# A change to a kernel

A Trainium2 kernel in raw Bass. Each change is traced through the code before it is run; then its result is given, and at the end why.

## The inputs

From the reference program:

~~~python
D_MODEL = 1024
BATCH = 1
SEQ = 256
DEPTH = 1
HEAD_DIM = 64
RWKV_HEADS = D_MODEL // HEAD_DIM
RWKV_WIDTH = RWKV_HEADS * HEAD_DIM
DECAY_LORA = 64
AAA_LORA = 64
GATE_LORA = 160
RWKV_COLS = 3 * RWKV_WIDTH + DECAY_LORA + AAA_LORA + GATE_LORA
GN_EPS = 64e-5
ATTN_PAIRS = ((128, 1), (512, 4), (2048, 16))
ATTN_GROUPS = 3
ATTN_HEADS_PER_GROUP = 4
ATTN_HEADS = ATTN_GROUPS * ATTN_HEADS_PER_GROUP
ATTN_WIDTH = ATTN_HEADS * HEAD_DIM
N_BRANCHES = 2
IN_COLS = RWKV_COLS + 3 * ATTN_WIDTH + N_BRANCHES * D_MODEL
D_FF = 2816
RMS_EPS = 1e-6
NEG_INF = -1e30
DEPTH_2 = 2
CTX_LEN = 256
GRID_W = 64
NORM_EPS = 1e-6
ML_HEADS = 4
ML_DK = 256
ML_DV = 256
ML_W = ML_HEADS * ML_DV
ML_CHUNK = 128
DA_HEADS = 8
DA_DH = 64
DA_DV = 2 * DA_DH
DA_QK_W = DA_HEADS * 2 * DA_DH
DA_V_W = DA_HEADS * DA_DV
Q_BLOCK = 128
ROPE_BASE = 10000.0
FN_GROUPS = 4
FN_GC = 256
FN_W = FN_GROUPS * FN_GC
N_BRANCH = 3
D_FF_2 = -(-8 * D_MODEL // (3 * 256)) * 256
D_IN = sum(IN_SPLITS)
def setup_inputs(seed=0):
    out = dict(first_inputs(seed))
    for name, value in second_inputs(seed + 1).items():
        if name != "x":
            out[name + "_2"] = value
    return out
def setup_inputs(seed=0):
    import zlib
    import numpy as np
    out = dict(_drawn_inputs(seed))
    spreads = {}
    factors = {'b_gate': 4.469,
     'rwkv_w2': 8.0,
     'rwkv_a0': 5.036,
     'rwkv_k_k': 2.939,
     'rwkv_ln_b': 8.0,
     'attn_q_norm': 8.0,
     'attn_k_norm': 8.0,
     'norm_g_2': 5.396,
     'ml_head_g_2': 8.0,
     'da_lam_2': 3.852,
     'da_head_g_2': 8.0,
     'final_g_2': 2.789}
    for name, (base, spread) in spreads.items():
        noise = np.random.default_rng([zlib.crc32(name.encode()), seed]).standard_normal(out[name].shape)
        drawn = base * np.exp(spread * noise) if base else spread * noise
        out[name] = __import__('jax').numpy.asarray(drawn.astype(out[name].dtype))
    for name, factor in factors.items():
        out[name] = (out[name] * factor).astype(out[name].dtype)
    return out
~~~

## The kernel

This version passes the check below. Parts that the changes do not touch are left out, as marked.

~~~python
import math
from contextlib import ExitStack
import concourse.bass as bass
from concourse import mybir
F32 = mybir.dt.float32
ALU = mybir.AluOpType
ACT = mybir.ActivationFunctionType
AX = mybir.AxisListType
P = 128
D = 1024
KT = D // P
T = 256
FF = 2816
FT = FF // P
SLOTS = 3
SLAB = 32 * P
# ... lines 17 to 24 left out
    def add(name, slabs, done, act, dve, down=False):
# ... lines 26 to 45 left out
    for la in range(2):
# ... lines 47 to 65 left out
        self.act_end = act0 + slabs * act
# ... lines 67 to 83 left out
ST, ORDER = make_stages()
# ... lines 85 to 99 left out
class Tally:
# ... lines 101 to 103 left out
    def at(self, name):
# ... lines 105 to 109 left out
    def wait(self, name, k=1):
        self.n[name] = self.n.get(name, 0) + k
        self.eng.wait_ge(self.sems[name], self.at(name))
    def step(self, ins):
        ins.then_inc(self.sems[self.own], 1)
        self.wait(self.own)
    def out(self, ins, name):
        ins.then_inc(self.sems[name], 1)
        self.wait(name)
# ... lines 119 to 129 left out
PCOL = {}
# ... lines 131 to 135 left out
    for la in range(2):
# ... lines 137 to 147 left out
C2 = {"ml": 0, "dft_t": 1792, "dft_c": 2816, "cos": 3840, "sin": 4096, "perm": 4352}
C2_N = 4480
CHUNK_WORDS = 2560
def program(nc, x_in, ctx_in, wide_in, down_in, par_in, const_in, const1_in, const2_in, out, dbg=None):
    with ExitStack() as ctx:
        sem_names = [
            "landed0", "landed1", "landed2", "loads", "block2_free", "consts2", "out_done",
            "tile_done", "act_out", "dve_out", "silu_ready",
            "act_steps", "dve_steps",
            "squares_ready", "sums_ready", "means_ready", "roots_ready", "h_ready", "x_ready",
            "shift_staged", "shift_done", "lora_ready", "rwkv_in_ready", "rwkv_mid",
# ... lines 159 to 165 stand in the diff
        def sb(name, n):
            return ctx.enter_context(nc.sbuf_tensor(name, [P, n], F32))
        ring = sb("weights", SLOTS * SLAB)
        par = sb("params", NPAR)
        com = sb("common", C_COMMON)
        C = sb("masks", max(C2_N, C1_N + CHUNK_WORDS))
        X = sb("x_T", KT * 2 * T)
        H = sb("h_T", KT * 2 * T)
        G = sb("merged_T", KT * 2 * T)
        A = sb("arena", 20480)
# ... lines 176 to 179 left out
        bank = [ctx.enter_context(nc.psum_tensor(f"bank{b}", [P, 512], F32)) for b in range(8)]
        ident, ones, pair = com[:, 0:128], com[:, 128:256], com[:, 256:384]
        def pc(name, k=0, n=1):
            base = PCOL[name][0]
# ... lines 184 to 191 left out
        X2, H2, G2 = tiles(X, 0, KT, 2 * T), tiles(H, 0, KT, 2 * T), tiles(G, 0, KT, 2 * T)
        HALF = KT * T
        def wtile(st, j, q, n=P):
            base = st.slot(j) * SLAB + q * P
# ... lines 196 to 203 left out
        lam = small[:, 256:260]
        stat = small[:, 260:400]
# ... lines 206 to 210 left out
        def ml_keys(d, q):
            if q < 2:
                own = list(range(0, q + 1)) if d == 0 else list(range(q, 2))
                return own + [2, 3]
            return list(range(2, q + 1)) if d == 0 else list(range(q, 4))
        def token_outputs_back(t, transpose, base, qtiles, nf):
            y = tiles(A, base, 4, D)
            t.wait("dve_for_pe")
            for k in range(nf):
                if k >= 4:
                    t.wait("dve_for_pe")
                for q in range(qtiles):
                    last = transpose(bank[4 + k % 4][:, q * P:(q + 1) * P], y[:, q, k * P:(k + 1) * P])
                last.then_inc(S["pe_for_dve"], 1)
            t.wait("dve_for_pe", 4)
# ... lines 226 to 229 left out
        ROWS_NCM = A[:, 18448:18960]
        ROWS_EM = A[:, 18960:19472]
        ROWS_1 = A[:, 19472:19984]
        ML_COLS = A[:, 19984:20048].rearrange("p (n c d h) -> p n c d h", n=2, c=4, d=2)
        small_c = cond[:, :].rearrange("p (k s) -> p k s", k=KT)
        lam_in = small[:, 16:18]
        Y_ML = 12304
# ... lines 237 to 242 stand in the diff
        @block.sync
        def _(sp):
# ... lines 245 to 247 left out
            sp.dma_start(C[:, 0:C1_N], const1_in).then_inc(S["loads"], 16)
            for n, st in enumerate(ORDER):
                if st.name == "l0_ml_q":
                    sp.wait_ge(S["block2_free"], 1)
                    sp.dma_start(C[:, 0:C2_N], const2_in).then_inc(S["consts2"], 16)
                    sp.dma_start(H2[:, :, T:], ctx_in).then_inc(S["consts2"], 16)
                def load(j, i, st=st):
                    if st.slab0 + j >= SLOTS:
                        sp.wait_ge(S["tile_done"], used_by(st.slab0 + j - SLOTS) + i * SLOTS * st.done)
                    src = (wide_in, st.wide0) if st.words == SLAB else (down_in, st.down0)
                    base = st.slot(j) * SLAB
                    k = src[1] + j + i * SLOTS
                    view = src[0][bass.ds(k, 1)].rearrange("a p n -> (a p) n")
                    sp.dma_start(ring[:, base:base + st.words], view).then_inc(S[f"landed{st.slot(j)}"], 16)
                over_slabs(sp, st.slabs, load, SLOTS)
        @block.tensor
        def _(pe):
            t = Tally(pe, S, None)
            mm = nc.tensor.matmul
            def matmul(out, lhsT, rhs, start=True, stop=True):
                return mm(out, lhsT, rhs, start=start, stop=stop, skip_group_check=True)
            def transpose(out, in_):
                return nc.tensor.transpose(out, in_, ident[0:in_.shape[0], 0:in_.shape[0]])
            def enter(st):
                if st.act0:
                    pe.wait_ge(S["act_out"], st.act0)
# ... lines 274 to 277 left out
            def project(st, rhs, n, kt=KT, drains=None):
                enter(st)
                def body(j, i):
                    arrived(st, j, i)
                    for c in range(4):
                        if j >= 1:
                            name, pos = drains[c]
                            per = st.act if name == "act_out" else st.dve
                            base = st.act0 if name == "act_out" else st.dve0
                            pe.wait_ge(S[name], base + per * (j - 1) + pos + 1 + i * (SLOTS * per))
                        for k in range(kt):
                            last = matmul(bank[c][:, 0:n], wtile(st, j, c * kt + k), rhs(k), start=k == 0, stop=k == kt - 1)
                        last.then_inc(S["tile_done"], 1)
                over_slabs(pe, st.slabs, body, 1)
            by_act = [("act_out", c) for c in range(4)]
            by_dve = [("dve_out", c) for c in range(4)]
            by_pairs = [("dve_out", c % 2) for c in range(4)]
            def project_tokens(st, lhs, n_tok, width, groups=4):
                enter(st)
                for j in range(st.slabs):
                    arrived(st, j)
                    for q in range(n_tok):
                        if j >= 1:
                            name = "act_out" if st.act else "dve_out"
                            base, per = (st.act0, st.act) if st.act else (st.dve0, st.dve)
                            pe.wait_ge(S[name], base + per * (j - 1) + q + 1)
                        for k in range(KT):
                            last = matmul(bank[q][:, 0:width], lhs(k, q), wtile(st, j, 0, KT * width)[:, k * width:(k + 1) * width],
                                          start=k == 0, stop=k == KT - 1)
                        last.then_inc(S["tile_done"], 1)
# ... lines 308 to 326 left out
                    last.then_inc(S["tile_done"], 1)
# ... lines 328 to 346 left out
                last.then_inc(S["tile_done"], 1)
# ... lines 348 to 366 left out
                    last.then_inc(S["tile_done"], 1)
# ... lines 368 to 395 left out
                    last.then_inc(S["tile_done"], 1)
# ... lines 397 to 482 left out
            t.wait("dve_for_pe")
# ... lines 484 to 487 left out
            last.then_inc(S["pe_for_dve"], 1)
# ... lines 489 to 491 left out
            project(ST["dil_qk"], lambda k: H1[:, k], T, drains=by_act)
            project_tokens(ST["dil_v"], lambda k, q: H1[:, k, q * P:(q + 1) * P], 2, 384)
            for half in range(2):
                if half == 0:
                    t.wait("act_for_pe")
                else:
                    t.wait("dve_for_pe")
                for b in range(3):
                    src = A[:, 7680 + (3 * half + b) * 512:7680 + (3 * half + b + 1) * 512]
                    last = matmul(bank[4 + b][:, :], pair, src)
                last.then_inc(S["pe_for_dve"], 1)
            t.wait("dve_for_pe")
            y1 = tiles(A, 13824, 2, 768)
            def dil_scores(h):
                if h >= 2:
                    t.wait("probs_in")
                rows = slice(64 * (h % 2), 64 * (h % 2) + 64)
# ... lines 509 to 522 stand in the diff
                for q in range(2):
                    for k in range(2):
# ... lines 525 to 535 stand in the diff
            for q in range(2):
                for b in range(2):
                    for c in range(3):
                        last = transpose(bank[4 + 2 * q + b][:, c * P:(c + 1) * P], y1[:, q, (3 * b + c) * P:(3 * b + c + 1) * P])
            last.then_inc(S["pe_for_dve"], 1)
            merge("dil", H1, tiles(A, 0, 6, T), T, kt=6)
            pe.wait_ge(S["dve_out"], ST["mix_out"].dve0)
            t.wait("dve_for_pe")
            project(ST["mix_out"], lambda k: G1[:, k], T, drains=by_dve)
# ... lines 545 to 547 left out
            for la in range(2):
                nq = 2 * T if la == 0 else T
                p = f"l{la}_"
                qtiles = nq // P
# ... lines 552 to 565 stand in the diff
                        last = transpose(bank[5 + n][:, c * P:(c + 1) * P], rows_gi_em(n)[:, c * P:(c + 1) * P])
                last.then_inc(S["pe_for_dve"], 1)
# ... lines 568 to 612 stand in the diff
                def keys_of(q):
                    return (0, 4) if q < 2 else (2, 4)
                def da_scores(n):
                    h, q = units[n]
                    k0, k1 = keys_of(q)
                    if n >= 2:
                        t.wait("probs_in")
                    for m in range(2):
# ... lines 621 to 647 stand in the diff
                merge(p + "da", H2, tiles(A, 0, KT, 2 * T), nq)
                project_tokens(ST[p + "fn"], lambda k, q: H2[:, k, q * P:(q + 1) * P], qtiles, 512)
                pe.wait_ge(S["act_out"], ST[p + "fn"].act_end)
# ... lines 651 to 676 left out
                t.wait("dve_for_pe")
                project(ST[p + "out"], lambda k: G2[:, k, 0:nq], nq, drains=by_dve)
# ... lines 679 to 682 left out
        def _(act):
            t = Tally(act, S, "act_steps")
            af = nc.scalar.activation
            def tiles_of(st, body):
                def one(j, i):
                    for c in range(st.act):
                        act.wait_ge(S["tile_done"], st.done0 + st.done * j + c + 1 + i * (SLOTS * st.done))
                        ins = body(c, j, i)
                        ins.then_inc(S["act_out"], 1)
                        act.wait_ge(S["act_out"], st.act0 + st.act * j + c + 1 + i * (SLOTS * st.act))
                over_slabs(act, st.slabs, one, 0)
# ... lines 694 to 700 left out
            def ffn(name, width):
                st = ST[name + "_up"]
                base = silu_count[0]
# ... lines 704 to 706 left out
                        act.wait_ge(S["tile_done"], st.done0 + 4 * j + c + 1 + i * (4 * SLOTS))
# ... lines 708 to 712 left out
            def merge(name, width, bias=None, gates_at=16384):
                gt = tiles(A, gates_at, 4, 2 * T)
                for half in range(2):
                    st = ST[f"{name}_gate{half}"]
                    act.wait_ge(S["dve_out"], st.dve0)
                    tiles_of(st, lambda c, j, i: af(gt[:, c, 0:width], bank[c][:, 0:width], ACT.Sigmoid,
                                                    bias=pc(bias[0], bias[1] + 4 * half + c) if bias else 0.0))
# ... lines 720 to 730 left out
                        act.wait_ge(S["tile_done"], st.done0 + st.done * j + c + 1)
# ... lines 732 to 741 left out
            for q in range(24):
                j, c = q // 3, q % 3
                act.wait_ge(S["tile_done"], st.done0 + q + 1)
                src = bank[q % 4][:, 0:T]
# ... lines 746 to 752 left out
            act.wait_ge(S["act_out"], st.act_end)
            t.wait("dve_for_act")
# ... lines 755 to 761 left out
            t.wait("dve_for_act")
            t.out(af(slot(sBH), slot(sL), ACT.Exp), "act_for_dve")
            t.wait("dve_for_act")
            t.out(af(slot(sKH), slot(sL), ACT.Exp, scale=-1.0), "act_for_dve")
            t.wait("dve_for_act")
# ... lines 767 to 774 left out
                act.wait_ge(S["tile_done"], ada_st.done0 + j + 1 + i * SLOTS)
# ... lines 776 to 786 left out
            t.wait("dve_for_act")
# ... lines 788 to 792 left out
            for j in range(3):
                for c in range(4):
                    act.wait_ge(S["tile_done"], st.done0 + 4 * j + c + 1)
                    af(qk[:, 4 * j + c], bank[c][:, 0:T], ACT.Copy).then_inc(S["act_out"], 1)
            act.wait_ge(S["act_out"], st.act_end)
            t.out(af(A[:, 7680:10752], A[:, 3072:6144], ACT.Square), "act_for_pe")
# ... lines 799 to 813 stand in the diff
            merge("dil", T, bias=("b_gate", 8))
            norm(X1, T)
            ffn("ffn2", T)
            for la in range(2):
                nq = 2 * T if la == 0 else T
                qtiles = nq // P
                p = f"l{la}_"
                t.wait("pe_for_act")
                t.out(af(lam[:, 0:2], bank[5][:, 0:2], ACT.Exp), "act_for_dve")
# ... lines 823 to 833 stand in the diff
                t.step(af(ROWS_L, ROWS_L, ACT.Exp, scale=-1.0))
# ... lines 835 to 846 stand in the diff
                t.out(af(stat[:, 16:32], stat[:, 0:16], ACT.Sqrt), "act_for_dve")
                o_gate = tiles(A, 4096, KT, 2 * T)
                tiles_of(ST[p + "ml_o"], lambda c, j, i: af(o_gate[:, 4 * j + c, 0:nq], bank[c][:, 0:nq], ACT.Sigmoid))
                merge(p + "ml", nq)
                act.wait_ge(S["dve_out"], ST[p + "da_q"].dve0)
                tiles_of(ST[p + "da_q"], lambda c, j, i: af(qT[:, 4 * j + c, 0:nq], bank[c][:, 0:nq], ACT.Copy))
# ... lines 853 to 869 stand in the diff
                t.out(af(stat[:, 64:96], stat[:, 32:64], ACT.Sqrt), "act_for_dve")
                merge(p + "da", nq)
# ... lines 872 to 889 left out
            t.wait("dve_for_act")
# ... lines 891 to 893 left out
        def _(dve):
            t = Tally(dve, S, "dve_steps")
            tt, ts, stt = nc.vector.tensor_tensor, nc.vector.tensor_scalar, nc.vector.scalar_tensor_tensor
            mul, add, sub = ALU.mult, ALU.add, ALU.subtract
            def tiles_of(st, body, cs=(0, 1, 2, 3)):
                def one(j, i):
                    for n, c in enumerate(cs):
                        dve.wait_ge(S["tile_done"], st.done0 + st.done * j + c + 1 + i * (SLOTS * st.done))
                        ins = body(n, j, i)
                        ins.then_inc(S["dve_out"], 1)
                        dve.wait_ge(S["dve_out"], st.dve0 + st.dve * j + n + 1 + i * (SLOTS * st.dve))
                over_slabs(dve, st.slabs, one, 0)
# ... lines 906 to 931 left out
            def ffn(name, x, width, gate=None):
                st = ST[name + "_up"]
                base = silu_count[0]
                tmp = tiles(A, FT * 2 * T, 2, width)
                def one(j, i):
                    for c in range(2):
                        dve.wait_ge(S["tile_done"], st.done0 + 4 * j + 2 + c + 1 + i * (4 * SLOTS))
                        dve.wait_ge(S["silu_ready"], base + 2 * j + c + 1 + i * (2 * SLOTS))
                        dst = A[:, bass.ds((2 * j + c) * width + i * (2 * SLOTS * width), width)]
# ... lines 941 to 946 left out
                    dve.wait_ge(S["tile_done"], st.done0 + j + 1)
# ... lines 948 to 964 left out
                        dve.wait_ge(S["tile_done"], st.done0 + c + 1)
# ... lines 966 to 972 left out
            def say(name):
                t.out(nc.vector.memset(stat[0:1, 139:140], 0.0), name)
# ... lines 975 to 1021 left out
            t.out(nc.vector.tensor_copy(d3, e_last), "dve_for_act")
# ... lines 1023 to 1059 left out
            with dve.Fori(0, NCH // 2) as i:
              t.loop(i, {"gram_psum": 2, "gram_ready": 2, "tok_ready": 2, "pow_psum": 14, "pow_ready": 14, "scan_psum": 2,
                         "u_ready": 2, "o_psum": 2, "s_ready": 2, "chunk_free": 2, "dve_steps": 28, "ada_psum": 3, "ada_free": 3})
              for half in range(2):
# ... lines 1064 to 1096 left out
                for g in range(2):
                    t.step(tt(om, bank[2 + g][:, :], head, mul))
                    t.step(nc.vector.tensor_reduce(slot(sL)[:, bass.ds(i * (2 * P) + half * P + g * 64, 64)], om.rearrange("p (h n) -> p n h", h=8),
                                                   axis=AX.X, op=add))
# ... lines 1101 to 1116 left out
            t.wait("act_for_dve")
            t.step(nc.vector.reciprocal(root, root))
            t.out(tt(o3, o3, bc(root, 2, 64), mul), "dve_for_pe")
            t.wait("pe_for_dve")
# ... lines 1121 to 1130 left out
            for j in range(2):
                for q in range(2):
                    dve.wait_ge(S["tile_done"], st.done0 + 2 * j + q + 1)
                    copy(v1[:, q, j * 384:(j + 1) * 384], bank[q][:, 0:384]).then_inc(S["dve_out"], 1)
            dve.wait_ge(S["dve_out"], st.dve_end)
            for half in range(2):
                t.wait("pe_for_dve")
                for b in range(3):
                    dst = A[:, 15360 + b * 512:15360 + (b + 1) * 512]
# ... lines 1140 to 1146 left out
                t.wait("act_for_dve")
                rs = A[:, 15360:16896]
                t.step(nc.vector.reciprocal(rs, rs))
                qkf = A[:, 3072 + half * 1536:3072 + (half + 1) * 1536]
# ... lines 1151 to 1173 stand in the diff
            t.step(nc.vector.tensor_reduce(mx, lse.rearrange("p (g u) -> p u g", g=3), axis=AX.X, op=ALU.max))
            t.out(tt(lse.rearrange("p (g u) -> p g u", g=3), lse.rearrange("p (g u) -> p g u", g=3), bc(mx, 1, 3), sub), "dve_for_act")
            t.wait("act_for_dve")
            t.step(nc.vector.tensor_reduce(mx, lse.rearrange("p (g u) -> p u g", g=3), axis=AX.X, op=add))
# ... lines 1178 to 1187 left out
            t.wait("pe_for_dve")
# ... lines 1189 to 1205 left out
            for la in range(2):
                nq = 2 * T if la == 0 else T
                qtiles = nq // P
# ... lines 1209 to 1215 left out
                t.wait("act_for_dve")
# ... lines 1217 to 1226 left out
                v2 = A[:, 8192:8192 + 4 * 1028].rearrange("p (s n) -> p s n", n=257)
# ... lines 1228 to 1231 left out
                t.wait("act_for_dve")
# ... lines 1233 to 1250 left out
                t.wait("act_for_dve")
                say("dve_for_pe")
                t.wait("pe_for_dve")
# ... lines 1254 to 1256 left out
                        if not (n == 1 and d == 1):
                            t.step(ins)
                t.out(ins, "dve_for_pe")
# ... lines 1260 to 1293 stand in the diff
                t.step(nc.vector.tensor_reduce(ms, G[:, :].rearrange("p (u n) -> p u n", n=256), axis=AX.X, op=add))
                t.out(ts(ms, ms, 1.0 / 256, EPS, mul, add), "dve_for_act")
                t.wait("act_for_dve")
# ... lines 1297 to 1300 left out
                def outputs_back(gain):
                    for k in range(KT):
                        t.wait("pe_for_dve")
                        t.out(ts(bT[:, k, 0:nq], bank[4 + k % 4][:, 0:nq], gain(k), None, mul), "dve_for_pe")
                outputs_back(lambda k: pc(p + "ml_g", k))
                dve.wait_ge(S["act_out"], ST[p + "ml_o"].act_end)
                o_gate = tiles(A, 4096, KT, 2 * T)
# ... lines 1308 to 1356 stand in the diff
                t.step(nc.vector.tensor_reduce(ms, A[:, 0:4096].rearrange("p (u n) -> p u n", n=P), axis=AX.X, op=add))
                t.out(ts(ms, ms, 1.0 / P, EPS, mul, add), "dve_for_act")
                t.wait("act_for_dve")
# ... lines 1360 to 1372 left out
                        dve.wait_ge(S["tile_done"], st.done0 + 4 * j + c + 1)
# ... lines 1374 to 1477 left out
    for la in range(2):
# ... lines 1479 to 1486 left out
    for la in range(2):
# ... lines 1488 to 1520 left out
    for la in range(2):
# ... lines 1522 to 1553 left out
~~~

## The check

Each version is built for the chip and then run in the instruction-level simulator with its race detector on. The run must end, and the outputs must be finite and agree with the reference within bounds. A version can fail by a data race, a semaphore race, a deadlock, NaN or inf, wrong values, a read of memory that it has not written, or a refusal by the build. The simulator fills memory that was never written with NaN and refuses most reads of bytes that still belong to an earlier tile.

## Change 1, to the kernel above

~~~diff
--- before.py
+++ after.py
@@ -159,7 +159,7 @@
             "pe_for_act", "pe_for_dve", "act_for_pe", "act_for_dve", "dve_for_pe", "dve_for_act",
             "chunk_staged", "tok_psum", "tok_ready", "gram_psum", "gram_ready", "pow_psum", "pow_ready",
             "scan_psum", "u_ready", "o_psum", "s_ready", "chunk_free",
-            "cond_ready", "ada_rows", "ada_psum", "ada_free",
+            "cond_ready", "ml_args", "ml_exps", "ml_weights", "ada_rows", "ada_psum", "ada_free",
             "scores", "probs_in", "probs", "pt_psum", "pt_ready", "pv_psum", "pv_out", "weights_out",
         ]
         S = {n: ctx.enter_context(nc.semaphore(n)) for n in sem_names}
@@ -237,6 +237,16 @@
         def rows_gi_em(n):
             return (ROWS_GI, ROWS_EM)[n]
         ROWS0 = 16400
+        PV_DA = [12 + 8 * 4, 12 + 2 * 8 * 4 + 8 * 2]
+        def DA_P(n, m=0):
+            base = 16384 + (n % 3) * 1024 + m * 512
+            return A[:, base:base + 512]
+        def DIL_P(h):
+            return A[:, 10752 + (h % 3) * 512:10752 + (h % 3) * 512 + 512].rearrange("p (q k) -> p q k", q=2)
+        def DIL_PT(h):
+            return A[:, 12288 + (h % 2) * 512:12288 + (h % 2) * 512 + 512]
+        def DA_PT(n):
+            return A[:, 19456 + (n % 2) * 512:19456 + (n % 2) * 512 + 512]
         def G_SQ(la):
             return A[:, 0:4096]
         block = ctx.enter_context(nc.Block())
@@ -509,14 +519,14 @@
                 for q in range(2):
                     last = matmul(bank[h % 2][:, q * T:(q + 1) * T], qk[rows, h // 2, q * P:(q + 1) * P], qk[rows, 6 + h // 2])
                 last.then_inc(S["scores"], 1)
-            def dil_values(h):
-                pr = A[:, 10752 + (h % 2) * 512:10752 + (h % 2) * 512 + 512].rearrange("p (q k) -> p q k", q=2)
-                pt = A[:, 11776 + (h % 2) * 512:11776 + (h % 2) * 512 + 512].rearrange("p (q k) -> p q k", q=2)
+            def dil_turn(h):
                 t.wait("probs")
                 for q in range(2):
                     for k in range(2):
-                        last = transpose(bank[4 + h % 2][:, (2 * q + k) * P:(2 * q + k + 1) * P], pr[:, q, k * P:(k + 1) * P])
+                        last = transpose(bank[4 + h % 2][:, (2 * q + k) * P:(2 * q + k + 1) * P], DIL_P(h)[:, q, k * P:(k + 1) * P])
                 last.then_inc(S["pt_psum"], 1)
+            def dil_values(h):
+                pt = DIL_PT(h).rearrange("p (q k) -> p q k", q=2)
                 t.wait("pt_ready")
                 if h >= 2:
                     t.wait("pv_out")
@@ -525,11 +535,13 @@
                         last = matmul(bank[6 + h % 2][:, q * 64:(q + 1) * 64], pt[:, q, k * P:(k + 1) * P], v1[:, k, h * 64:(h + 1) * 64],
                                       start=k == 0, stop=k == 1)
                 last.then_inc(S["pv_psum"], 1)
-            for h in range(12):
-                dil_scores(h)
-                if h:
-                    dil_values(h - 1)
-            dil_values(11)
+            for h in range(15):
+                if h < 12:
+                    dil_scores(h)
+                if 2 <= h < 14:
+                    dil_turn(h - 2)
+                if h >= 3:
+                    dil_values(h - 3)
             t.wait("probs_in", 2)
             t.wait("pv_out", 2)
             t.wait("dve_for_pe")
@@ -552,14 +564,14 @@
                 t.wait("dve_for_pe")
                 matmul(bank[5][:, 0:2], ones[0:64, :], lam_in[0:64, :]).then_inc(S["pe_for_act"], 1)
                 norm_sums(2 * T)
-                project(ST[p + "ml_q"], lambda k: H2[:, k, 0:nq], nq, drains=by_act)
-                project(ST[p + "ml_k"], lambda k: H2[:, k], 2 * T, drains=by_act)
-                project_tokens(ST[p + "ml_v"], lambda k, q: H2[:, k, q * P:(q + 1) * P], 4, 512)
                 t.wait("dve_for_pe")
                 gw = tiles(G, 0, KT, P)
                 for k in range(KT):
                     last = matmul(bank[4][:, :], gw[:, k], H2[:, k], start=k == 0, stop=k == KT - 1)
                 last.then_inc(S["pe_for_act"], 1)
+                project(ST[p + "ml_q"], lambda k: H2[:, k, 0:nq], nq, drains=by_act)
+                project(ST[p + "ml_k"], lambda k: H2[:, k], 2 * T, drains=by_act)
+                project_tokens(ST[p + "ml_v"], lambda k, q: H2[:, k, q * P:(q + 1) * P], 4, 512)
                 t.wait("dve_for_pe")
                 for n in range(2):
                     for c in range(4):
@@ -568,45 +580,59 @@
                 t.wait("dve_for_pe")
                 qT, kT = tiles(A, 0, KT, 2 * T), tiles(A, 4096, KT, 2 * T)
                 v2 = A[:, 8192:8192 + 4 * 1028].rearrange("p (s n) -> p s n", s=4)
+                def ml_shift_row(h, d):
+                    r = 64 * d + h
+                    matmul(bank[d][:, 0:nq], ident[:, r:r + 1].to_broadcast([P, P]), ROWS_NCM[:, 0:nq]).then_inc(S["scores"], 1)
+                def ml_scores(h, s):
+                    for kk in range(2):
+                        last = matmul(bank[4 + s][:, 0:nq], kT[:, 2 * h + kk, s * P:(s + 1) * P], qT[:, 2 * h + kk, 0:nq],
+                                      start=kk == 0, stop=kk == 1)
+                    last.then_inc(S["scores"], 1)
+                def ml_values(h, d):
+                    at = G[:, d * 2048:(d + 1) * 2048].rearrange("p (s q) -> p s q", s=4)
+                    for q in range(qtiles):
+                        keys = ml_keys(d, q)
+                        if (h, d) != (0, 0) or q >= 2:
+                            t.wait("pv_out")
+                        for n, s in enumerate(keys):
+                            last = matmul(bank[2 + q % 2][:, 0:257], at[:, s, q * P:(q + 1) * P], v2[:, s, h * 257:(h + 1) * 257],
+                                          start=n == 0, stop=n == len(keys) - 1)
+                        last.then_inc(S["pv_psum"], 1)
+                ml_shift_row(0, 0)
+                for s in range(4):
+                    ml_scores(0, s)
+                ml_shift_row(0, 1)
                 for h in range(4):
-                    if h:
-                        t.wait("dve_for_pe")
+                    t.wait("ml_weights", 4)
+                    ml_values(h, 0)
+                    if h < 3:
+                        ml_shift_row(h + 1, 0)
                     for s in range(4):
-                        for kk in range(2):
-                            last = matmul(bank[4 + s][:, 0:nq], kT[:, 2 * h + kk, s * P:(s + 1) * P], qT[:, 2 * h + kk, 0:nq],
-                                          start=kk == 0, stop=kk == 1)
-                    for d in range(2):
-                        r = 64 * d + h
-                        last = matmul(bank[d][:, 0:nq], ident[:, r:r + 1].to_broadcast([P, P]), ROWS_NCM[:, 0:nq])
-                    last.then_inc(S["scores"], 1)
-                    for d in range(2):
-                        at = G[:, d * 2048:(d + 1) * 2048].rearrange("p (s q) -> p s q", s=4)
-                        t.wait("probs")
-                        for q in range(qtiles):
-                            keys = ml_keys(d, q)
-                            if (h, d) != (0, 0) or q >= 2:
-                                t.wait("pv_out")
-                            for n, s in enumerate(keys):
-                                last = matmul(bank[2 + q % 2][:, 0:257], at[:, s, q * P:(q + 1) * P], v2[:, s, h * 257:(h + 1) * 257],
-                                              start=n == 0, stop=n == len(keys) - 1)
-                            last.then_inc(S["pv_psum"], 1)
+                        t.wait("ml_weights")
+                        if h < 3:
+                            ml_scores(h + 1, s)
+                    if h < 3:
+                        ml_shift_row(h + 1, 1)
+                    ml_values(h, 1)
                 t.wait("pv_out", 2)
                 token_outputs_back(t, transpose, 12304, qtiles, 8)
                 enter(ST[p + "ml_o"])
                 project(ST[p + "ml_o"], lambda k: H2[:, k, 0:nq], nq, drains=by_act)
                 merge(p + "ml", H2, tiles(A, 0, KT, 2 * T), nq)
+                perm = C[:, C2["perm"]:C2["perm"] + P]
+                def rotate(name, src, first):
+                    pe.wait_ge(S["act_out"], ST[p + name].act_end)
+                    for n in range(4):
+                        if n >= 2 or not first:
+                            t.wait("dve_for_pe")
+                        for c in range(2):
+                            last = matmul(bank[4 + n % 2][:, c * T:(c + 1) * T], perm, src[:, 2 * n + c, 0:T])
+                        last.then_inc(S["pe_for_dve"], 1)
                 project(ST[p + "da_q"], lambda k: H2[:, k, 0:nq], nq, drains=by_act)
+                rotate("da_q", qT, True)
                 project(ST[p + "da_k"], lambda k: H2[:, k], 2 * T, drains=by_act)
+                rotate("da_k", kT, False)
                 project_tokens(ST[p + "da_v"], lambda k, q: H2[:, k, q * P:(q + 1) * P], 4, 512)
-                pe.wait_ge(S["act_out"], ST[p + "da_v"].act_end)
-                perm = C[:, C2["perm"]:C2["perm"] + P]
-                for n in range(8):
-                    src = (qT, kT)[n // 4]
-                    if n >= 2:
-                        t.wait("dve_for_pe")
-                    for c in range(2):
-                        last = matmul(bank[4 + n % 2][:, c * T:(c + 1) * T], perm, src[:, 2 * (n % 4) + c, 0:T])
-                    last.then_inc(S["pe_for_dve"], 1)
                 t.wait("dve_for_pe", 2)
                 v3 = tiles(A, 8192, 4, D)
                 units = [(h, q) for h in range(8) for q in range(qtiles)]
@@ -621,27 +647,31 @@
                         rows = slice(64 * m, 64 * m + 64)
                         last = matmul(bank[4 * m + n % 2][:, 0:(k1 - k0) * P], qT[rows, h, q * P:(q + 1) * P], kT[rows, h, k0 * P:k1 * P])
                     last.then_inc(S["scores"], 1)
+                def da_turn(n):
+                    h, q = units[n]
+                    k0, k1 = keys_of(q)
+                    t.wait("probs")
+                    pr = DA_P(n)
+                    for k in range(k1 - k0):
+                        last = transpose(bank[2 + n % 2][:, k * P:(k + 1) * P], pr[:, k * P:(k + 1) * P])
+                    last.then_inc(S["pt_psum"], 1)
                 def da_values(n):
                     h, q = units[n]
                     k0, k1 = keys_of(q)
-                    t.wait("probs")
-                    pr = A[:, 16384 + (n % 2) * 1024:16384 + (n % 2) * 1024 + 512]
-                    pt = A[:, 18432 + (n % 2) * 512:18432 + (n % 2) * 512 + 512]
-                    for k in range(k1 - k0):
-                        last = transpose(bank[2 + n % 2][:, k * P:(k + 1) * P], pr[:, k * P:(k + 1) * P])
-                    last.then_inc(S["pt_psum"], 1)
                     t.wait("pt_ready")
                     if n >= 2:
                         t.wait("pv_out")
                     for k in range(k1 - k0):
-                        last = matmul(bank[6 + n % 2][:, 0:P], pt[:, k * P:(k + 1) * P], v3[:, k0 + k, h * P:(h + 1) * P],
+                        last = matmul(bank[6 + n % 2][:, 0:P], DA_PT(n)[:, k * P:(k + 1) * P], v3[:, k0 + k, h * P:(h + 1) * P],
                                       start=k == 0, stop=k == k1 - k0 - 1)
                     last.then_inc(S["pv_psum"], 1)
-                for n in range(len(units)):
-                    da_scores(n)
-                    if n:
-                        da_values(n - 1)
-                da_values(len(units) - 1)
+                for n in range(len(units) + 3):
+                    if n < len(units):
+                        da_scores(n)
+                    if 2 <= n < len(units) + 2:
+                        da_turn(n - 2)
+                    if n >= 3:
+                        da_values(n - 3)
                 t.wait("probs_in", 2)
                 t.wait("pv_out", 2)
                 token_outputs_back(t, transpose, 12288, qtiles, 8)
@@ -799,15 +829,22 @@
             for _ in range(2):
                 t.wait("dve_for_act")
                 t.out(af(A[:, 15360:16896], A[:, 15360:16896], ACT.Sqrt), "act_for_dve")
-            for h in range(12):
-                pr = A[:, 10752 + (h % 2) * 512:10752 + (h % 2) * 512 + 512].rearrange("p (q k) -> p q k", q=2)
-                t.wait("weights_out")
-                for q in range(2):
-                    ins = af(pr[:, q], pr[:, q], ACT.Exp, bias=stat[:, 24 + 2 * h + q:25 + 2 * h + q],
-                             accum_out=stat[:, 48 + 2 * h + q:49 + 2 * h + q])
-                    if q == 0:
-                        t.step(ins)
-                t.out(ins, "probs")
+            for n in range(14):
+                if n < 12:
+                    h = n
+                    t.wait("weights_out")
+                    for q in range(2):
+                        ins = af(DIL_P(h)[:, q], DIL_P(h)[:, q], ACT.Exp, bias=stat[:, 24 + 2 * h + q:25 + 2 * h + q],
+                                 accum_out=stat[:, 48 + 2 * h + q:49 + 2 * h + q])
+                        if q == 0:
+                            t.step(ins)
+                    t.out(ins, "probs")
+                if n >= 2:
+                    h = n - 2
+                    t.wait("pt_psum")
+                    if h >= 2:
+                        act.wait_ge(S["pv_psum"], h - 1)
+                    t.out(af(DIL_PT(h), bank[4 + h % 2][:, :], ACT.Copy), "pt_ready")
             t.out(af(stat[:, 0:24], stat[:, 48:72], ACT.Ln), "act_for_dve")
             t.wait("dve_for_act")
             t.out(af(stat[:, 0:24], stat[:, 0:24], ACT.Exp), "act_for_dve")
@@ -823,11 +860,6 @@
                 norm(X2, 2 * T)
                 qT, kT = tiles(A, 0, KT, 2 * T), tiles(A, 4096, KT, 2 * T)
                 t.wait("dve_for_act")
-                tiles_of(ST[p + "ml_q"], lambda c, j, i: af(qT[:, 4 * j + c, 0:nq], bank[c][:, 0:nq], ACT.Copy))
-                tiles_of(ST[p + "ml_k"], lambda c, j, i: af(kT[:, 4 * j + c], bank[c][:, :], ACT.Copy, scale=1.0 / 16))
-                v2 = A[:, 8192:8192 + 4 * 1028].rearrange("p (s h n) -> p s h n", s=4, h=4)
-                tiles_of(ST[p + "ml_v"], lambda c, j, i: af(v2[:, c, 2 * j:2 * j + 2, 0:256],
-                                                            bank[c][:, :].rearrange("p (h n) -> p h n", h=2), ACT.Copy))
                 t.wait("pe_for_act")
                 t.step(af(ROWS_X, bank[4][:, :], ACT.Identity, bias=pc(p + "gate_b")))
                 t.step(af(ROWS_L, ROWS_X, ACT.Abs))
@@ -835,12 +867,17 @@
                 t.out(af(ROWS_L, ROWS_L, ACT.Ln, bias=1.0), "act_for_dve")
                 t.wait("dve_for_act")
                 t.out(af(ROWS_EM, ROWS_EM, ACT.Exp), "act_for_dve")
+                tiles_of(ST[p + "ml_q"], lambda c, j, i: af(qT[:, 4 * j + c, 0:nq], bank[c][:, 0:nq], ACT.Copy))
+                tiles_of(ST[p + "ml_k"], lambda c, j, i: af(kT[:, 4 * j + c], bank[c][:, :], ACT.Copy, scale=1.0 / 16))
+                v2 = A[:, 8192:8192 + 4 * 1028].rearrange("p (s h n) -> p s h n", s=4, h=4)
+                tiles_of(ST[p + "ml_v"], lambda c, j, i: af(v2[:, c, 2 * j:2 * j + 2, 0:256],
+                                                            bank[c][:, :].rearrange("p (h n) -> p h n", h=2), ACT.Copy))
                 for h in range(4):
                     for d in range(2):
                         at = G[:, d * 2048:(d + 1) * 2048].rearrange("p (s q) -> p s q", s=4)
                         for s in range(4):
-                            t.wait("dve_for_act")
-                            t.out(af(at[:, s, 0:nq], at[:, s, 0:nq], ACT.Exp), "act_for_dve")
+                            t.wait("ml_args")
+                            t.out(af(at[:, s, 0:nq], at[:, s, 0:nq], ACT.Exp), "ml_exps")
                 t.wait("dve_for_act")
                 t.out(af(G[:, :], A[:, Y_ML:Y_ML + 4096], ACT.Square), "act_for_dve")
                 t.wait("dve_for_act")
@@ -853,17 +890,25 @@
                 tiles_of(ST[p + "da_k"], lambda c, j, i: af(kT[:, 4 * j + c], bank[c][:, :], ACT.Copy))
                 v3 = tiles(A, 8192, 4, D)
                 tiles_of(ST[p + "da_v"], lambda c, j, i: af(v3[:, c, j * 512:(j + 1) * 512], bank[c][:, :], ACT.Copy))
-                t.wait("dve_for_act")
-                for n in range(8 * qtiles):
-                    w = 512 if n % qtiles < 2 else 256
-                    t.wait("weights_out")
-                    for m in range(2):
-                        pr = A[:, 16384 + (n % 2) * 1024 + m * 512:16384 + (n % 2) * 1024 + m * 512 + w]
-                        ins = af(pr, bank[4 * m + n % 2][:, 0:w], ACT.Exp, scale=0.125, bias=stat[:, 4 * (n % 2) + m:4 * (n % 2) + m + 1],
-                                 accum_out=stat[:, 4 * (n % 2) + 2 + m:4 * (n % 2) + 3 + m])
-                        if m == 0:
-                            t.step(ins)
-                    t.out(ins, "probs_in")
+                n_units = 8 * qtiles
+                for n in range(n_units + 2):
+                    if n < n_units:
+                        w = 512 if n % qtiles < 2 else 256
+                        t.wait("weights_out")
+                        sc = stat[:, 4 * (n % 3):4 * (n % 3) + 4]
+                        for m in range(2):
+                            ins = af(DA_P(n, m)[:, 0:w], bank[4 * m + n % 2][:, 0:w], ACT.Exp, scale=0.125, bias=sc[:, m:m + 1],
+                                     accum_out=sc[:, 2 + m:3 + m])
+                            if m == 0:
+                                t.step(ins)
+                        t.out(ins, "probs_in")
+                    if n >= 2:
+                        k = n - 2
+                        w = 512 if k % qtiles < 2 else 256
+                        t.wait("pt_psum")
+                        if k >= 2:
+                            act.wait_ge(S["pv_psum"], PV_DA[la] + k - 1)
+                        t.out(af(DA_PT(k)[:, 0:w], bank[2 + k % 2][:, 0:w], ACT.Copy), "pt_ready")
                 t.wait("dve_for_act")
                 t.out(af(G_SQ(la), A[:, 12288:16384], ACT.Square), "act_for_dve")
                 t.wait("dve_for_act")
@@ -1151,23 +1196,20 @@
                 t.out(stt(qkf, qkf, pc("q_norm" if half == 0 else "k_norm"), rs, mul, mul), "dve_for_pe")
             y1 = tiles(A, 13824, 2, 768)
             def dil_in(h):
-                pr = A[:, 10752 + (h % 2) * 512:10752 + (h % 2) * 512 + 512]
+                pr = A[:, 10752 + (h % 3) * 512:10752 + (h % 3) * 512 + 512]
                 t.wait("scores")
-                if h >= 2:
-                    pass
+                if h >= 3:
+                    t.wait("pt_ready")
                 t.out(tt(pr, bank[h % 2][:, :], C[:, C1["dil"] + (h // 4) * 512:C1["dil"] + (h // 4) * 512 + 512], add), "probs_in")
                 t.step(nc.vector.tensor_reduce(stat[:, 72 + 2 * h:74 + 2 * h], pr.rearrange("p (q k) -> p q k", q=2), axis=AX.X, op=ALU.max))
                 t.out(ts(stat[:, 24 + 2 * h:26 + 2 * h], stat[:, 72 + 2 * h:74 + 2 * h], -1.0, None, mul), "weights_out")
-            def dil_out(h):
-                t.wait("pt_psum")
-                t.out(copy(A[:, 11776 + (h % 2) * 512:11776 + (h % 2) * 512 + 512], bank[4 + h % 2][:, :]), "pt_ready")
-                t.wait("pv_psum")
-                t.out(copy(y1[:, :, h * 64:(h + 1) * 64], bank[6 + h % 2][:, 0:128].rearrange("p (q n) -> p q n", q=2)), "pv_out")
-            for h in range(12):
-                dil_in(h)
-                if h:
-                    dil_out(h - 1)
-            dil_out(11)
+            for h in range(15):
+                if h < 12:
+                    dil_in(h)
+                if h >= 3:
+                    k = h - 3
+                    t.wait("pv_psum")
+                    t.out(copy(y1[:, :, k * 64:(k + 1) * 64], bank[6 + k % 2][:, 0:128].rearrange("p (q n) -> p q n", q=2)), "pv_out")
             t.wait("act_for_dve")
             lse, mx = stat[:, 0:24], stat[:, 96:104]
             t.step(tt(lse, lse, stat[:, 72:96], add))
@@ -1260,34 +1302,39 @@
                 y2 = tiles(A, Y_ML, 4, D)
                 if nq < 2 * T:
                     t.step(nc.vector.memset(A[:, Y_ML + 2048:Y_ML + 4096], 0.0))
-                def num_out(h, d):
-                    for q in range(qtiles):
-                        t.wait("pv_psum")
-                        b = bank[2 + q % 2]
-                        den = stat[:, 100:101]
-                        t.step(ts(den, b[:, 256:257], -1.0, None, mul))
-                        t.step(stt(den, b[:, 256:257], ML_COLS[:, 1, q, d, h:h + 1], den, ALU.max, ALU.max))
-                        t.step(nc.vector.reciprocal(den, den))
-                        dst = y2[:, q, h * 256:(h + 1) * 256]
+                def num_out(h, d, q):
+                    t.wait("pv_psum")
+                    b = bank[2 + q % 2]
+                    den = stat[:, 100:101]
+                    t.step(ts(den, b[:, 256:257], -1.0, None, mul))
+                    t.step(stt(den, b[:, 256:257], ML_COLS[:, 1, q, d, h:h + 1], den, ALU.max, ALU.max))
+                    t.step(nc.vector.reciprocal(den, den))
+                    dst = y2[:, q, h * 256:(h + 1) * 256]
+                    if d == 0:
+                        t.out(ts(dst, b[:, 0:256], den, None, mul), "pv_out")
+                    else:
+                        t.out(stt(dst, b[:, 0:256], den, dst, mul, add), "pv_out")
+                def ml_arg(h, d, s):
+                    at = G[:, d * 2048 + s * 512:d * 2048 + s * 512 + nq]
+                    m0 = C2["ml"] + 896 * d + 384 - s * P
+                    t.out(stt(at, bank[d][:, 0:nq], ML_COLS[:, 0, s, d, h:h + 1], C[:, m0:m0 + nq], add, ALU.min), "ml_args")
+                blocks = [(h, d) for h in range(4) for d in range(2)]
+                for n, (h, d) in enumerate(blocks):
+                    t.wait("scores")
+                    ml_arg(h, d, 0)
+                    ml_arg(h, d, 1)
+                    for s in range(4):
+                        if s < 2:
+                            ml_arg(h, d, s + 2)
+                        t.wait("ml_exps")
                         if d == 0:
-                            t.out(ts(dst, b[:, 0:256], den, None, mul), "pv_out")
-                        else:
-                            t.out(stt(dst, b[:, 0:256], den, dst, mul, add), "pv_out")
-                for h in range(4):
-                    t.wait("scores")
-                    for d in range(2):
-                        at = G[:, d * 2048:(d + 1) * 2048].rearrange("p (s q) -> p s q", s=4)
-                        for s in range(4):
-                            mask = C[:, C2["ml"] + 896 * d + 384 - s * P:C2["ml"] + 896 * d + 384 - s * P + nq]
-                            t.out(stt(at[:, s, 0:nq], bank[d][:, 0:nq], ML_COLS[:, 0, s, d, h:h + 1], mask, add, ALU.min), "dve_for_act")
-                            t.wait("act_for_dve")
-                            ins = tt(at[:, s, 0:nq], at[:, s, 0:nq], bank[4 + s][:, 0:nq], mul)
-                            if s < 3:
-                                t.step(ins)
-                        t.out(ins, "probs")
-                        num_out(h, d)
-                    if h < 3:
-                        say("dve_for_pe")
+                            t.wait("scores")
+                        at = G[:, d * 2048 + s * 512:d * 2048 + s * 512 + nq]
+                        t.out(tt(at, at, bank[4 + s][:, 0:nq], mul), "ml_weights")
+                        if n and s < qtiles:
+                            num_out(*blocks[n - 1], s)
+                for q in range(qtiles):
+                    num_out(3, 1, q)
                 say("dve_for_act")
                 t.wait("act_for_dve")
                 ms, rt = stat[:, 0:16], stat[:, 16:32]
@@ -1308,49 +1355,43 @@
                 t.out(tt(bT[:, :, 0:nq], bT[:, :, 0:nq], o_gate[:, :, 0:nq], mul), "dve_for_pe")
                 merge(p + "ml", G2, nq, True)
                 qT, kT = tiles(A, 0, KT, 2 * T), tiles(A, 4096, KT, 2 * T)
-                dve.wait_ge(S["act_out"], ST[p + "da_v"].act_end)
                 for n in range(8):
+                    if n % 4 == 0:
+                        dve.wait_ge(S["act_out"], ST[p + ("da_q", "da_k")[n // 4]].act_end)
                     x2 = (qT, kT)[n // 4][:, 2 * (n % 4):2 * (n % 4) + 2, 0:T]
                     t.wait("pe_for_dve")
                     tmp = tiles(A, 16384, 2, T)
                     t.step(tt(tmp, bank[4 + n % 2][:, :].rearrange("p (a t) -> p a t", a=2), bc(C[:, C2["sin"]:C2["sin"] + T], 1, 2), mul))
                     t.step(tt(x2, x2, bc(C[:, C2["cos"]:C2["cos"] + T], 1, 2), mul))
                     t.out(tt(x2, x2, tmp, add), "dve_for_pe")
-                say("dve_for_act")
                 units = [(h, q) for h in range(8) for q in range(qtiles)]
                 y3 = tiles(A, 12288, 4, D)
                 if nq < 2 * T:
                     t.step(nc.vector.memset(A[:, 12288 + 2048:12288 + 4096], 0.0))
                 def da_in(n):
                     w = 512 if units[n][1] < 2 else 256
-                    st_ = stat[:, 4 * (n % 2):4 * (n % 2) + 4]
+                    sc = stat[:, 4 * (n % 3):4 * (n % 3) + 4]
                     t.wait("scores")
                     for m in range(2):
-                        t.step(nc.vector.tensor_reduce(st_[:, m:m + 1], bank[4 * m + n % 2][:, 0:w], axis=AX.X, op=ALU.max))
-                    t.out(ts(st_[:, 0:2], st_[:, 0:2], -0.125, None, mul), "weights_out")
+                        t.step(nc.vector.tensor_reduce(sc[:, m:m + 1], bank[4 * m + n % 2][:, 0:w], axis=AX.X, op=ALU.max))
+                    t.out(ts(sc[:, 0:2], sc[:, 0:2], -0.125, None, mul), "weights_out")
                 def da_mid(n):
                     w = 512 if units[n][1] < 2 else 256
-                    st_ = stat[:, 4 * (n % 2):4 * (n % 2) + 4]
-                    p0 = A[:, 16384 + (n % 2) * 1024:16384 + (n % 2) * 1024 + w]
-                    p1 = A[:, 16384 + (n % 2) * 1024 + 512:16384 + (n % 2) * 1024 + 512 + w]
+                    sc = stat[:, 4 * (n % 3):4 * (n % 3) + 4]
+                    p0, p1 = DA_P(n, 0)[:, 0:w], DA_P(n, 1)[:, 0:w]
                     t.wait("probs_in")
-                    t.step(nc.vector.reciprocal(st_[:, 2:4], st_[:, 2:4]))
-                    t.step(tt(st_[:, 3:4], st_[:, 3:4], lam[:, 2:3], mul))
-                    t.step(ts(p1, p1, st_[:, 3:4], None, mul))
-                    t.out(stt(p0, p0, st_[:, 2:3], p1, mul, add), "probs")
-                def da_out(n):
-                    h, q = units[n]
-                    w = 512 if q < 2 else 256
-                    t.wait("pt_psum")
-                    t.out(copy(A[:, 18432 + (n % 2) * 512:18432 + (n % 2) * 512 + w], bank[2 + n % 2][:, 0:w]), "pt_ready")
-                    t.wait("pv_psum")
-                    t.out(copy(y3[:, q, h * P:(h + 1) * P], bank[6 + n % 2][:, 0:P]), "pv_out")
-                da_in(0)
-                for n in range(len(units)):
-                    da_mid(n)
-                    if n + 1 < len(units):
-                        da_in(n + 1)
-                    da_out(n)
+                    t.step(nc.vector.reciprocal(sc[:, 2:4], sc[:, 2:4]))
+                    t.step(ts(p1, p1, sc[:, 3:4], lam[:, 2:3], mul, mul))
+                    t.out(stt(p0, p0, sc[:, 2:3], p1, mul, add), "probs")
+                for n in range(len(units) + 3):
+                    if n < len(units):
+                        da_in(n)
+                    if 1 <= n < len(units) + 1:
+                        da_mid(n - 1)
+                    if n >= 3:
+                        h, q = units[n - 3]
+                        t.wait("pv_psum")
+                        t.out(copy(y3[:, q, h * P:(h + 1) * P], bank[6 + (n - 3) % 2][:, 0:P]), "pv_out")
                 say("dve_for_act")
                 t.wait("act_for_dve")
                 ms, rt = stat[:, 32:64], stat[:, 64:96]
~~~

### Trace

1. The hunks, in order.
- Semaphores: `ml_args`, `ml_exps` and `ml_weights` are added.
- Helpers: `PV_DA` is added. `DA_P` takes three slots at A 16384..19456 and `DA_PT` two at 19456..20480. `DIL_P` takes three at 10752..12288 and `DIL_PT` two at 12288..13312.
- PE dilated: split into `dil_turn` and `dil_values`, with lags 2 and 3.
- PE ml: the gate matmul into bank 4 moves ahead of the q/k/v projections. Shift rows go to banks 0/1, scores to 4..7, values to 2/3.
- PE da: `rotate` follows each of da_q and da_k. `pe.wait_ge(... da_v.act_end)` is removed. The attention loop is split into three parts.
- ACT: the PT copies move here. The gate row arithmetic moves before the ml drains. One `t.wait("dve_for_act")` before the da loop goes.
- DVE: `dil_in`, the ml loop and the da loop are rewritten. The `da_v.act_end` wait and one `say("dve_for_act")` go.

2. Sizes. `DA_PT(1)` ends at 19456 + 1024 = 20480, the arena's size. `DIL_PT(1)` ends at 13312, below y1 at 13824, and `DIL_P` ends at 12288. Nothing runs out of bounds.

3. Dilated hand-off. DVE at h=3 rewrites slot 0 after one `pt_ready` wait, so the PE has already read P(0). At h=11 it has waited 9 times, covering unit 8, the previous user of slot 2. ACT's PT(h) copy waits for `pv_psum` >= h-1, so values(h-2) have read that buffer. `dil_turn(m)` writes bank 4+m%2 after values(m-2) waited for `pt_ready`, so that bank is drained. PE scores(h) need `probs_in` of h-2, which DVE produces at its trip h-2 with `pv_psum` of h-5 at most. No cycle forms, and the tails drain in order.

4. ml counts. PE increments `scores` in the order row(0,0), s0..s3, row(0,1), then row(1,0), s0..s3, row(1,1). DVE waits once per block and four more times at d=0, in the same order. DVE makes `ml_weights` 4 per block, and the PE takes 4 before `ml_values(h, 0)` and 4 singly after it. At h=3 the single waits still occur, so `ml_values(3, 1)` is covered. Does `ml_arg(1,0,0)` overwrite G while values(0,0) read it? Block (0,1) ran `num_out(0,0,q)` for every q < qtiles, each with a `pv_psum` wait, so the reads are over, for qtiles = 2 as well.

5. `PV_DA`. `pv_psum` stands at 12 after dilated. The ml of layer 0 adds 4*2*4 = 32, giving 44 = 12 + 8*4. Its da adds 32 and the ml of layer 1 adds 16, giving 92 = 12 + 64 + 16. Both constants agree.

6. Rotation counts. The PE waits twice in `rotate("da_q")`, four times in `rotate("da_k")`, then 2 more: 8 in all, against 8 DVE outs. Global piece m writes bank 4+m%2 after m-1 waits, so piece m-2 is drained. DVE waits for da_q's and da_k's `act_end` before each half. The removed `say` and ACT wait on `dve_for_act` balance each other.

7. The waits that went with the removed block. Formerly both PE and DVE waited for `ST[p + "da_v"].act_end`. What now orders ACT's last da_v drains before the reuse of banks 0..3? In `project_tokens`, slab j=1 waits for `base + per * (j - 1) + q + 1`, which is slab 0's drains only. ACT's `af(v3[:, c, j * 512:(j + 1) * 512], bank[c][:, :], ACT.Copy)` at j=1, c=0 reads bank 0 after `tile_done` and reports through `act_out`.
The PE then runs `t.wait("dve_for_pe", 2)`. DVE's eighth out depends on da_k's `act_end` and on the eighth `pe_for_dve`, which was issued before da_v began. Neither carries a da_v drain.
Next comes `da_scores(0)`: no wait for n < 2, and its m=0 matmul writes `bank[0]`. `da_scores(1)` writes `bank[1]`, also without a wait. The first wait reaching ACT past its da_v drains is `probs_in` at n=2.

8. Could another link close this? v3 itself is safe: `da_values(0)` follows `pt_ready`, which ACT emits after its drains. But bank 0 is overwritten at n=0, earlier on the PE. Matmuls keep order only among themselves, so ACT's read of bank 0 and the PE's write have no semaphore path. The PE still has three token groups of matmuls to run after filling bank 0, which makes a late drain unlikely in time, but gives no order. The Trainium skill's PSUM page says two engines on one bank and quadrant at once raise `PSUM_COLLISION` and must be guarded by semaphore. The suspicion stands for both layers.

9. The same shape earlier, in ml. ACT's gate arithmetic, ending in `t.out(af(ROWS_EM, ROWS_EM, ACT.Exp), "act_for_dve")`, formerly came after the ml_v drains, so `act_for_dve`, then DVE, then `dve_for_pe` carried them to the PE. It now comes before them. `ml_shift_row(0, 0)` writes bank 0 straight after the `dve_for_pe` waits, and ml_v's last drain of bank 0 is ordered only if the omitted DVE lines wait for `ml_v.act_end`. Those lines are left out, so this remains possible rather than shown. qT and kT are safe: slab 1 of ml_v waits on `act_out` beyond ml_k.

10. da loop. ACT writes `DA_P(n)` after the `pt_psum` wait for n-3 in its previous trip, so slot reuse is ordered. `sc` at n%3 is rewritten after `da_mid(n-3)`. `turn(m)` writes bank 2+m%2 after values(m-2) saw `pt_ready`. `turn(0)` into bank 2 follows `probs`, hence ACT's drains. `ts(p1, p1, sc[:, 3:4], lam[:, 2:3], mul, mul)` has two fp32 pointer scalars of one dtype, which is legal. At trip n DVE needs scores(n), which need `probs_in` of n-2; ACT gives that before waiting on `pt_psum` of n-2. No cycle.

11. Weighing. Counts, sizes and the deadlock search all close. The lost `da_v.act_end` wait leaves PE writes of banks 0 and 1 unordered with ACT's reads of the last da_v slab, and perhaps the same in ml a little earlier. The race detector should report an unordered PSUM access before any value is compared. The remaining doubt is whether it judges by order or by actual overlap in time.

Verdict before the run: it fails with a data race (chance of passing: 10 in 100).

### Result

The version failed with a data race.

~~~text
PsumBankConflict: PSUM bank conflict (core 0): PE WRITE(bank0) and the earlier Activation READ(bank0) both use PSUM bank 0, partitions 0-31, and nothing orders them: the earlier instruction is Activation instruction #268 and engine PE is only synchronized with Activation instructions through #267.
Prior Instruction I-7447 : ACT Activation wait:S[tile_done]>=256 out=[dt.float32@arena_set+8706:[[20480, 128], [257, 2], [1, 256]]] in=[dt.float32@bank0_set:[[512, 128], [1, 512]], 0, 1, 0] func=ActivationFunctionType.Copy  update:S[act_out]++1
Current Instruction I-2821 :  PE Matmult wait:S[dve_for_pe]>=12 out=[dt.float32@bank0_set:[[512, 128], [1, 512]]] in=[dt.float32@arena_set+18448:[[20480, 128], [1, 512]], dt.float32@common_set:[[384, 128], [0, 128]]] start_tensor_calc=True stop_tensor_calc=True tile_size=(128, 128) tile_position=(0, 0)  update:S[scores]++1
~~~

## Trying a fix

Step 9 found this as a possibility. `arena_set+8706` is 8192 + 2*257: ml_v's slab 1, c=0, ACT #268, reading bank 0. PE's write is `ml_shift_row(0, 0)`; its input 18448 is ROWS_NCM. PE needs `ml_v.act_end`; the da_v twin of step 7 needs its own.

~~~diff
--- before.py
+++ after.py
@@ -599,4 +599,5 @@
                                           start=n == 0, stop=n == len(keys) - 1)
                         last.then_inc(S["pv_psum"], 1)
+                pe.wait_ge(S["act_out"], ST[p + "ml_v"].act_end)
                 ml_shift_row(0, 0)
                 for s in range(4):
@@ -635,4 +636,5 @@
                 project_tokens(ST[p + "da_v"], lambda k, q: H2[:, k, q * P:(q + 1) * P], 4, 512)
                 t.wait("dve_for_pe", 2)
+                pe.wait_ge(S["act_out"], ST[p + "da_v"].act_end)
                 v3 = tiles(A, 8192, 4, D)
                 units = [(h, q) for h in range(8) for q in range(qtiles)]
~~~

Each wait puts every V drain of banks 0 to 3 before the first attention write, in both layers. ACT reaches those drains without needing anything PE issues after the wait, so no cycle forms, and no tallied count moves. The new ml and da loops have not yet been checked past this error, and the earlier gate arithmetic rests partly on omitted lines. A hidden second race is the main risk. Chance of passing: 85 in 100.

The patched version passed the check.

The run confirms that the patched version passes, though it was not run on a chip. The patch cures the reported fault. The da_v wait was not tested alone, so the run does not prove that half necessary; the code supports it. The rest of the change stays, and the printed lines show no third place to mend.

## Why change 1 failed

The rule comes from the message and from the Trainium skill's PSUM page: two engines on one bank and quadrant need a semaphore between them. Before the change, ACT drained `ml_v` first, and the gate arithmetic's `act_for_dve`, then `dve_for_pe`, carried those drains to the PE. A chip is exposed too, to `PSUM_COLLISION` or to wrong data in v2 if the drain is late, though three further token groups make that timing less likely.

The trace in hindsight. The verdict before the run was right. Step 7 asked what orders the last drains once the waits are gone, but it rested on the da_v site. The reported pair is the ml_v one, which step 9 described with the right mechanism and left as "possible rather than shown" because DVE lines were left out. The message settles that doubt: no omitted line carried the last `ml_v` drains to the PE. It also settles step 11's doubt in part, since the checker objects that "nothing orders them". The failing run stopped before the da_v site, so that race was never reported. The patched version has a wait at each place. Steps 7 and 9 are the deciding ones, and both hold.

To carry over. When a change moves a producer's hand-off chain ahead of its PSUM drains, or deletes an `act_end` wait, check that the next matmul into those banks is still ordered after the last slab's drains, by a wait of its own or by a chain of semaphores through another engine, since the in-loop waits cover only the slab before.
